# A change to a kernel

A Trainium2 kernel in raw Bass. Each change is traced through the code before it is run; then its result is given, and at the end why.

## The inputs

From the reference program:

~~~python
D_MODEL = 2048
BATCH = 1
SEQ = 256
DEPTH = 1
SSM_EXPAND = 2
D_INNER = SSM_EXPAND * D_MODEL
SSM_HEAD_DIM = 64
SSM_HEADS = D_INNER // SSM_HEAD_DIM
SSM_GROUPS = 8
SSM_STATE = 128
SSM_CONV = 4
SSM_CHUNK = 128
SSM_GN = SSM_GROUPS * SSM_STATE
SSM_CONV_DIM = D_INNER + 2 * SSM_GN
ATTN_HEADS = 32
ATTN_KV_HEADS = 4
ATTN_HEAD_DIM = 64
ATTN_GROUP = ATTN_HEADS // ATTN_KV_HEADS
ATTN_WIDTH = ATTN_HEADS * ATTN_HEAD_DIM
KV_WIDTH = ATTN_KV_HEADS * ATTN_HEAD_DIM
WINDOW = 128
N_BRANCH = 2
D_FF = 5632
FFN_CONV = 3
NORM_EPS = 1e-5
IN_SPLITS = (D_INNER, D_INNER + SSM_CONV_DIM, D_INNER + SSM_CONV_DIM + SSM_HEADS,
             D_INNER + SSM_CONV_DIM + SSM_HEADS + ATTN_WIDTH,
             D_INNER + SSM_CONV_DIM + SSM_HEADS + ATTN_WIDTH + KV_WIDTH,
             D_INNER + SSM_CONV_DIM + SSM_HEADS + ATTN_WIDTH + 2 * KV_WIDTH)
IN_PROJ_DIM = D_INNER + SSM_CONV_DIM + SSM_HEADS + ATTN_WIDTH + 2 * KV_WIDTH + N_BRANCH * D_MODEL
def setup_inputs(seed: int = 0) -> dict:
    key = jax.random.key(seed)
    ks = jax.random.split(key, 20)
    f32 = jnp.float32
    L = DEPTH
    def nrm(k, shape, scale):
        return jax.random.normal(k, shape, f32) * scale
    dt0 = jnp.exp(jax.random.uniform(ks[5], (L, SSM_HEADS), f32, np.log(1e-3), np.log(1e-1)))
    dt_bias = dt0 + jnp.log(-jnp.expm1(-dt0))
    return {
        'x': nrm(ks[0], (BATCH, SEQ, D_MODEL), 1.0),
        'attn_norm_w': 1.0 + nrm(ks[1], (L, D_MODEL), 0.02),
        'w_in': nrm(ks[2], (L, D_MODEL, IN_PROJ_DIM), D_MODEL ** -0.5),
        'ssm_conv_w': nrm(ks[3], (L, SSM_CONV, SSM_CONV_DIM), SSM_CONV ** -0.5),
        'ssm_conv_b': nrm(ks[4], (L, SSM_CONV_DIM), 0.02),
        'dt_bias': dt_bias,
        'a_log': jnp.log(jax.random.uniform(ks[6], (L, SSM_HEADS), f32, 1.0, 16.0)),
        'd_skip': 1.0 + nrm(ks[7], (L, SSM_HEADS), 0.02),
        'ssm_norm_w': 1.0 + nrm(ks[8], (L, D_INNER), 0.02),
        'attn_sinks': nrm(ks[9], (L, ATTN_HEADS), 0.5),
        'w_ssm_out': nrm(ks[10], (L, D_INNER, D_MODEL), D_INNER ** -0.5),
        'w_attn_out': nrm(ks[11], (L, ATTN_WIDTH, D_MODEL), ATTN_WIDTH ** -0.5),
        'w_o': nrm(ks[12], (L, D_MODEL, D_MODEL), D_MODEL ** -0.5),
        'ffn_norm_w': 1.0 + nrm(ks[13], (L, D_MODEL), 0.02),
        'w_ffn_in': nrm(ks[14], (L, D_MODEL, 2 * D_FF), D_MODEL ** -0.5),
        'ffn_conv_w': nrm(ks[15], (L, FFN_CONV, D_FF), FFN_CONV ** -0.5),
        'ffn_conv_b': nrm(ks[16], (L, D_FF), 0.02),
        'w_ffn_out': nrm(ks[17], (L, D_FF, D_MODEL), D_FF ** -0.5),
        'final_norm_w': 1.0 + nrm(ks[18], (D_MODEL,), 0.02),
    }
def setup_inputs(seed=0):
    import zlib
    import numpy as np
    out = dict(_drawn_inputs(seed))
    spreads = {}
    factors = {'attn_norm_w': 3.119,
     'ssm_conv_b': 3.874,
     'd_skip': 64.0,
     'ssm_norm_w': 5.382,
     'attn_sinks': 12.249,
     'ffn_norm_w': 3.886,
     'ffn_conv_b': 5.672,
     'final_norm_w': 8.07}
    for name, (base, spread) in spreads.items():
        noise = np.random.default_rng([zlib.crc32(name.encode()), seed]).standard_normal(out[name].shape)
        drawn = base * np.exp(spread * noise) if base else spread * noise
        out[name] = __import__('jax').numpy.asarray(drawn.astype(out[name].dtype))
    for name, factor in factors.items():
        out[name] = (out[name] * factor).astype(out[name].dtype)
    return out
~~~

## The kernel

This version passes the check below. Parts that the changes do not touch are left out, as marked.

~~~python
from contextlib import ExitStack
import concourse.bass as bass
from concourse import mybir
F32 = mybir.dt.float32
F32R = mybir.dt.float32r
ALU = mybir.AluOpType
ACT = mybir.ActivationFunctionType
AX = mybir.AxisListType
ds = bass.ds
P = 128
SEQ = 256
TT = SEQ // P
D = 2048
KD = D // P
DI = 4096
SH, HD = 64, 64
G, NS = 8, 128
HG = SH // G
GW = DI // G
# ... lines 20 to 23 left out
EPS = 1e-5
# ... lines 25 to 28 left out
C_C = C_B + G * NS
C_DT = C_C + G * NS
# ... lines 31 to 34 left out
SLOTS = 4
SLOT = 1024
# ... lines 37 to 41 left out
U_G, G_UN = U_DT + 1, 20
U_X, X_UN = U_G + G_UN * G, 16
U_Q, Q_UN = U_X + X_UN, 8
# ... lines 45 to 53 left out
J_X = J_G + 5 * G // 2
# ... lines 55 to 58 left out
H_X = H_G + 5 * G
# ... lines 60 to 69 left out
def build(nc, x, params, w_in, w_ssm, w_attn, w_o, w_fi, w_fo, fnorm, out):
    wv = {n: w.rearrange("(k p) n -> p k n", p=P)
          for n, w in (("in", w_in), ("ssm", w_ssm), ("attn", w_attn), ("o", w_o), ("fi", w_fi), ("fo", w_fo))}
    x_v = x.rearrange("(t p) d -> t p d", p=P)
    out_v = out.rearrange("(t p) d -> t p d", p=P)
    with ExitStack() as ctx:
        top = (nc.sbuf_base + 511) // 512 * 512
        end = nc.sbuf_usable_end
        def place(name, shape, at, dt=F32):
            size = 4
            for s in shape[1:]:
                size *= s
            assert at + size <= end, (name, at + size, end)
            return nc.alloc_sbuf_tensor_at(name, shape, dt, offset=at), (at + size + 31) // 32 * 32
        raw, top = place("raw", [P, SLOTS, SLOT], top)
        hi, top = place("hi", [P, SLOTS, SLOT], top, F32R)
        lo, top = place("lo", [P, SLOTS, SLOT], top, F32R)
        u_at = top
        uHL, top = place("uHL", [P, KD, 2, SEQ], top, F32R)
# ... lines 89 to 95 stand in the diff
        rstd1, top = place("rstd1", [P, TT], top)
        rb, top = place("rb", [P, TT, P], top)
        rt, top = place("rt", [P, SEQ], top)
        region = (top + 511) // 512 * 512
        KB, NA, NSM = 1024, 48, DI // P
        acts, _ = place("acts", [P, NA, SEQ], region)
        aL, _ = place("aL", [P, NA, SEQ], region, F32R)
        aHs, _ = place("aHs", [P, NSM, SEQ], region + 48 * KB, F32R)
        aHa, _ = place("aHa", [P, NA - NSM, SEQ], region + 80 * KB, F32R)
        mraw, _ = place("mraw", [P, TT, D], region + 96 * KB)
        sgs, tail = place("sgs", [P, TT, W5], region + 112 * KB)
        sga, _ = place("sga", [P, TT, W5], tail)
        x_tok, a = place("x_tok", [P, TT, D], region)
        xsq, a = place("xsq", [P, D // 2], a)
        lg, a = place("lg", [P, 4, 2, 3 * P], region + 80 * KB)
        kcur, a = place("kcur", [P, SEQ], a)
        vcur, a = place("vcur", [P, TT, HD], a)
        dist, a = place("dist", [P, 3 * P], a)
        nslope, a = place("nslope", [P, AH], a)
        stat, a = place("stat", [P, 4, 6, 4], a)
        assert a <= region + 96 * KB
        kdup, a = place("kdup", [P, KVH, SEQ], region + 96 * KB)
        vtok, a = place("vtok", [P, TT, KVH * HD], a)
        qT, a = place("qT", [P, 4, SEQ], a)
        pT, a = place("pT", [P, 2, 2 * 3 * P], a)
        assert a <= region + 112 * KB
# ... lines 122 to 128 stand in the diff
        sv, a = place("sv", [P, 6, SEQ], a)
        szb, a = place("szb", [P, 4, SEQ], a)
        xd, a = place("xd", [P, TT, GW], a)
        rows_b, a = place("rows_b", [P, HG, TT, P], a)
# ... lines 133 to 138 stand in the diff
        cs, _ = place("cs", [P, 2, SEQ], region + 112 * KB)
        disti, _ = place("disti", [P, 3 * P], region + 112 * KB, mybir.dt.int32)
        masks, a = place("masks", [P, 3, P], tail)
        triu = masks[:, 0, :]
        strict, a = place("strict", [P, P], a)
        dtt, a = place("dtt", [P, 2, TT, SH], a)
        acol, a = place("acol", [P, 3, SH], a)
        dch, a = place("dch", [P, DI // P], a)
        assert a <= region + 120 * KB
        hb, _ = place("hb", [P, 2, SEQ], region + 120 * KB)
        cum_rows = nc.dram_tensor("cum_rows", (G, HG * SEQ), F32, kind="Internal").ap()
        mH, a = place("mH", [P, KD, SEQ], region, F32R)
        mL, a = place("mL", [P, KD, SEQ], a, F32R)
        hH, a = place("hH", [P, KF, SEQ], region, F32R)
        hL, a = place("hL", [P, KF, SEQ], a, F32R)
        h1, a = place("h1", [P, TT, D], a)
        fw, a = place("fw", [P, D], a)
        gv, a = place("gv", [P, 2, SEQ], a)
        ht, a = place("ht", [P, 2, SEQ], a)
# ... lines 158 to 161 left out
        ps = ctx.enter_context(nc.psum_tensor("ps", [P, 8, 512], F32))
        A, B, M = 0, 2, 4
        def sem(name):
            return ctx.enter_context(nc.semaphore(name))
        raw_landed = [sem(f"raw_landed{i}") for i in range(SLOTS)]
        hi_ready, lo_ready, unit_used = sem("hi_ready"), sem("lo_ready"), sem("unit_used")
        pair_free = {A: sem("pair_a_free"), B: sem("pair_b_free")}
        x_landed = [sem(f"x_landed{j}") for j in range(4)]
        h1_landed = [sem(f"h1_landed{t}") for t in range(TT)]
        norm_landed, par_landed, fw_landed = sem("norm_landed"), sem("par_landed"), sem("fw_landed")
        ident_ready, consts_ready, squares_done = sem("ident_ready"), sem("consts_ready"), sem("squares_done")
        mean_ready, rstd_ready = sem("mean_ready"), sem("rstd_ready")
        panel_added, rb_ready, rt_turned = sem("panel_added"), sem("rb_ready"), sem("rt_turned")
        norm_turned, uh_ready, u_ready = sem("norm_turned"), sem("uh_ready"), sem("u_ready")
        dt_abs, dt_exp, dt_done, dt_turned, dtt_ready = (sem("dt_abs"), sem("dt_exp"), sem("dt_done"),
                                                         sem("dt_turned"), sem("dtt_ready"))
        cum_done, acol_ready, cum_stored = sem("cum_done"), sem("acol_ready"), sem("cum_stored")
        k_turned, kdup_ready, k_cur, v_cur = sem("k_turned"), sem("kdup_ready"), sem("k_cur"), sem("v_cur")
        q_scaled = sem("q_scaled")
        scores_done, logits_done, max_ready = sem("scores_done"), sem("logits_done"), sem("max_ready")
        exps_done, probs_ready, probs_turned, pt_ready = (sem("exps_done"), sem("probs_ready"),
                                                          sem("probs_turned"), sem("pt_ready"))
        pv_done, attn_out = sem("pv_done"), sem("attn_out")
        sv_ready, z_scaled, rows_landed, rows_used = sem("sv_ready"), sem("z_scaled"), sem("rows_landed"), sem("rows_used")
# ... lines 186 to 193 stand in the diff
        merged, m_turned, mh_ready, ml_ready = sem("merged"), sem("m_turned"), sem("mh_ready"), sem("ml_ready")
        gs_ready, fconv_first, fconv_done, gelu_ready = (
            sem("gs_ready"), sem("fconv_first"), sem("fconv_done"), sem("gelu_ready"))
        ht_ready, hh_ready, hl_ready = sem("ht_ready"), sem("hh_ready"), sem("hl_ready")
        tile0_done = sem("tile0_done")
        y_final, out_written = (sem("y_final_vector"), sem("y_final_scalar")), sem("out_written")
        def pcol(name, i=0, n=1):
            return par[:, ds(i + PC[name], n)]
        block = ctx.enter_context(nc.Block())
        @block.sync
        def _(sp):
            def load_x(j):
                for t in range(TT):
                    c = slice(j * W5, (j + 1) * W5)
                    sp.dma_start(x_tok[:, t, c], x_v[t][:, c]).then_inc(x_landed[j], 16)
            def load(s, d, src, kt, w):
                if s >= SLOTS:
                    sp.wait_ge(lo_ready, d + (s - SLOTS + 1))
# ... lines 212 to 236 left out
            def group(g, d):
                for i in range(4):
                    stream(U_G + i, d, "in", 8 * (i % 2), 8, g * NS + (C_B, C_C)[i // 2], P)
                columns(U_G + 4, d, "in", g * GW + C_X, KD)
                columns(U_G + 8, d, "in", g * GW + (C_X + W2), KD)
                columns(U_G + 12, d, "in", g * GW + C_Z, KD)
            def group_end(g, d):
                columns(U_G + 16, d, "in", g * GW + (C_Z + W2), KD)
            def row_load(g):
                sp.dma_start(rows_b[:].rearrange("p h c n -> p (h c n)"),
                             cum_rows[g:g + 1, :].to_broadcast([P, HG * SEQ])).then_inc(rows_landed, 16)
# ... lines 248 to 253 left out
            for g in range(1, G):
# ... lines 255 to 261 left out
            with sp.Fori(1, KVH) as q:
# ... lines 263 to 268 left out
            with sp.Fori(0, M_IT - 1) as m:
# ... lines 270 to 276 left out
            for j in range(1, 4):
                rows(U_O + 8 * j, 0, "o", j * W5, KD)
            sp.dma_start(fw[:], fnorm.to_broadcast([P, D])).then_inc(fw_landed, 16)
            with sp.Fori(0, F_IT) as f:
                d = f * F_UN
                columns(U_F, d, "fi", f * W2, KD)
                columns(U_F + 4, d, "fi", f * W2 + FF, KD)
            with sp.Fori(0, E_IT) as e:
                for j in range(2):
                    rows(U_E + (KF // 2) * j, e * E_UN, "fo", e * (2 * W5) + j * W5, KF)
            for t in range(TT):
                for j in range(2):
                    sp.wait_ge(y_final[j], t + 1)
                    sp.dma_start(out_v[t][:, OUT_COLS[j]], yw[:, t, OUT_COLS[j]]).then_inc(out_written, 16)
            sp.wait_ge(out_written, 16 * 2 * TT)
        @block.gpsimd
        def _(po):
            po.memset(ident[:], 0.0)
            po.drain()
# ... lines 296 to 302 stand in the diff
                po.memset(nslope[:, h:h + 1], -2.0 ** (-8.0 / AH * (h + 1)))
            po.iota(disti[:, 0:P], [[-1, P]], base=0, channel_multiplier=1)
            po.iota(disti[:, P:3 * P], [[-1, 2 * P]], base=P, channel_multiplier=1)
            po.drain()
            for i in (0, 2):
                po.affine_select(out=masks[:, i, :], in_=masks[:, i, :], compare_op=ALU.is_ge, fill=0.0,
                                 base=0, pattern=[[1, P]], channel_multiplier=-1)
            po.affine_select(out=strict[:], in_=strict[:], compare_op=ALU.is_ge, fill=0.0,
                             base=-1, pattern=[[-1, P]], channel_multiplier=1)
            po.tensor_copy(dist[:], disti[:])
            po.drain()
            po.affine_select(out=dist[:, 0:P], in_=dist[:, 0:P], compare_op=ALU.is_ge, fill=BIG,
                             base=0, pattern=[[-1, P]], channel_multiplier=1)
            po.affine_select(out=dist[:, P:3 * P], in_=dist[:, P:3 * P], compare_op=ALU.is_ge, fill=BIG,
                             base=P, pattern=[[-1, 2 * P]], channel_multiplier=1)
            po.drain()
            po.affine_select(out=dist[:, P:3 * P], in_=dist[:, P:3 * P], compare_op=ALU.is_ge, fill=BIG,
                             base=-1, pattern=[[1, 2 * P]], channel_multiplier=-1).then_inc(consts_ready, 1)
            def root(n, t0=0, t1=TT):
# ... lines 322 to 332 stand in the diff
                po.tensor_copy(vcur[:], vtok[:, :, ds(h * HD, HD)]).then_inc(v_cur, 1)
            def q_scaled_in(j, pair, n):
                po.wait_ge(pair_free[pair], n)
                q = qT[:, 2 * j:2 * j + 2, :]
                po.tensor_tensor(q, q, rt[:, None, :].to_broadcast([P, 2, SEQ]), ALU.mult).then_inc(q_scaled, 1)
            po.wait_ge(kdup_ready, 1)
            k_static(0)
            v_static(0)
            q_scaled_in(0, A, J_X + 1)
            q_scaled_in(1, B, J_X + 1)
            with po.Fori(1, KVH) as h:
                q_scaled_in(0, A, h + J_Q)
                po.wait_ge(scores_done, h * 4)
                k_static(h)
                q_scaled_in(1, B, h + J_Q)
                po.wait_ge(pv_done, h * 4)
                v_static(h)
            root(2)
            root(3, 0, 1)
            root(4, 1, 2)
        @block.scalar
        def _(act):
# ... lines 355 to 362 left out
            def x_squares(t, j):
                for i in range(2):
                    act.wait_ge(x_landed[2 * j + i], 16 * TT)
                act.drain()
                return act.activation(xsq[:], x_tok[:, t, j * (D // 2):(j + 1) * (D // 2)], ACT.Square,
                                      accum_out=ss[:, t, j:j + 1])
            def tile_hi(name, base, k):
                act.wait_ge(norm_turned, base + k + 1)
                act.activation(uHL[:, k, 0, :], ps[:, M + k % 4, 0:SEQ], ACT.Identity,
# ... lines 372 to 388 left out
            def dt_keep():
                act.wait_ge(unit_used, U_DT + 1)
                act.activation(hb[0:SH, 0], ps[0:SH, M + 1, SEQ:2 * SEQ], ACT.Copy)
                act.activation(hb[0:SH, 1], ps[SH:P, M + 1, 0:SEQ], ACT.Copy).then_inc(half_kept, 1)
# ... lines 393 to 406 left out
            def att_turned(h, i):
                act.wait_ge(probs_turned, h * 4 + (i + 1))
                act.activation(pT[:, i % 2], ps[:, M + 2:M + 4, :].rearrange("p b n -> p (b n)")[:, 0:6 * P],
                               ACT.Copy).then_inc(pt_ready, 1)
            def att_keep(h, i):
                act.wait_ge(pv_done, h * 4 + (i + 1))
                act.activation(acts[:, ds(h * 4 + (NSM + i), 1), :].rearrange("p a n -> p (a n)"),
                               ps[:, M + 3, SEQ:2 * SEQ], ACT.Copy).then_inc(attn_out, 1)
            def att_side(h, u, older=True, newer=True):
                if u == 1 and older:
# ... lines 417 to 419 left out
                if u == 3:
                    if older:
# ... lines 422 to 425 left out
                if u == 5:
                    if older:
# ... lines 428 to 454 left out
            def decays(k):
                act.drain()
# ... lines 457 to 466 left out
            def y_squares(k):
                act.wait_ge(y_gated, k + 1)
                act.activation(ysq[:], y[:], ACT.Square).then_inc(y_squared, 1)
# ... lines 470 to 504 left out
            def keys_side(u):
# ... lines 506 to 519 left out
                if u == 5:
                    act.wait_ge(k_turned, 1)
                    act.activation(kdup[:].rearrange("p (a h) n -> p a (h n)", a=2), ps[:, M + 2:M + 4, :],
                                   ACT.Copy, scale=HD ** -0.5).then_inc(kdup_ready, 1)
                if u == 15:
                    act.wait_ge(cum_done, 1)
                    act.activation(acol[:].rearrange("p a n -> p (a n)"), ps[:, M + 1, 0:3 * SH], ACT.Copy)
                    act.activation(act_rows[:], ps[0:SH, M + 1, SEQ:2 * SEQ], ACT.Copy).then_inc(acol_ready, 1)
            group(0, 0, 0, keys_side)
            group(1, 1, 0, lambda u: ssd_side(0, u))
            with act.Fori(1, G // 2) as it:
# ... lines 531 to 538 left out
            for u in range(X_UN):
# ... lines 540 to 549 left out
                ssd_side(G - 1, u, 13)
# ... lines 551 to 553 left out
            def q_block(h, body, older=True):
                for u in range(Q_UN):
                    hi_of(U_Q + u, h * Q_UN)
                    if u == 2 and older:
# ... lines 558 to 562 left out
            def first_head(u):
                if u == 0:
                    gate(sgs, A, U_X + X_UN, sgs_ready)
                if u == 7:
                    act.wait_ge(y_kept, G)
                att_side(0, u, older=False)
            q_block(0, first_head, older=False)
# ... lines 570 to 574 left out
            with act.Fori(1, KVH - 1) as h:
# ... lines 576 to 585 left out
            for u in range(M_UN):
# ... lines 587 to 599 left out
                elif u < 14:
                    act.drain()
                    attn_hi(u - 10)
                merge_gates(0, u)
            with act.Fori(1, M_IT - 1) as m:
# ... lines 605 to 608 left out
            def merged_hi(i):
                act.wait_ge(m_turned, i + 1)
                act.activation(mH[:, 4 * i:4 * i + 4, :], ps[:, M:M + 4, 0:SEQ],
# ... lines 612 to 622 left out
            def square_panel(n, j):
                act.wait_ge(panel_added, n)
                for t in range(TT):
                    act.drain()
# ... lines 627 to 666 left out
            with act.Fori(1, F_IT) as f:
# ... lines 668 to 694 left out
            for t in range(TT):
                act.wait_ge(panel_added, 8 + t)
                act.drain()
                act.activation(sqo[:], h1[:, t, 3 * W5:D], ACT.Square, accum_out=ss[:, t, 3:4]).then_inc(squares_done, 1)
                act.wait_ge(rstd_ready, 3 + t)
                act.activation(yw[:, t, OUT_COLS[1]], yw[:, t, OUT_COLS[1]], ACT.Copy,
                               scale=rstd[:, t:t + 1]).then_inc(y_final[1], 1)
        @block.vector
        def _(ve):
            def lo_of(s, d):
                ve.wait_ge(hi_ready, d + (s + 1))
                ve.tensor_tensor(lo[:, s % SLOTS, :], raw[:, s % SLOTS, :], hi[:, s % SLOTS, :].bitcast(F32),
                                 ALU.subtract).then_inc(lo_ready, 1)
            def mean(n, t0=0, t1=TT):
                ve.tensor_reduce(ssum[:, t0:t1, None], ss[:, t0:t1, 0:n], op=ALU.add, axis=AX.X)
                ve.drain()
                ve.tensor_scalar(ssum[:, t0:t1], ssum[:, t0:t1], 1.0 / D, EPS, ALU.mult, ALU.add).then_inc(mean_ready, 1)
            def tile_lo(name, base, k):
                ve.wait_ge(uh_ready, base + k + 1)
                ve.scalar_tensor_tensor(out=uHL[:, k, 1, :], in0=ps[:, M + k % 4, 0:SEQ], scalar=pcol(name, k),
                                        in1=uHL[:, k, 0, :].bitcast(F32), op0=ALU.mult,
                                        op1=ALU.subtract).then_inc(u_ready, 1)
# ... lines 717 to 727 left out
            def spread(n):
                ve.wait_ge(rstd_ready, n)
                ve.tensor_copy(rb[:], rstd[:, :, None].to_broadcast([P, TT, P])).then_inc(rb_ready, 1)
            def take_rt(n):
                ve.wait_ge(rt_turned, n)
                ve.tensor_copy(rt[:], ps[:, M, 0:SEQ])
                ve.drain()
            def halves(dst, pair, n):
                ve.wait_ge(half_kept, n)
                ve.tensor_tensor(dst, ps[:, pair:pair + 2, 0:SEQ], hb[:], ALU.add).then_inc(pair_free[pair], 1)
            def scaled(dst, pair, n):
                halves(dst, pair, n)
                ve.drain()
                return ve.tensor_tensor(dst, dst, rt[:, None, :].to_broadcast([P, 2, SEQ]), ALU.mult)
# ... lines 742 to 744 left out
            ve.tensor_copy(rstd1[:], rstd[:])
            ve.drain()
            spread(1)
            ve.wait_ge(hi_ready, U_DT + 1)
            ve.tensor_tensor(dt_hl[:, :, 1, :], raw[:, U_DT % SLOTS, :].rearrange("p (k n) -> p k n", n=SH),
                             dt_hl[:, :, 0, :].bitcast(F32), ALU.subtract).then_inc(lo_ready, 1)
            W = lambda i: dtw[:, i, :]
            def dt_take():
                ve.wait_ge(half_kept, 1)
                ve.wait_ge(par_landed, 16)
                ve.tensor_tensor(W(0), ps[0:SH, M + 1, 0:SEQ], hb[0:SH, 0], ALU.add)
                ve.drain()
                ve.tensor_tensor(W(0), W(0), hb[0:SH, 1], ALU.add)
                ve.drain()
                ve.tensor_tensor(W(0), W(0), rt[0:SH, :], ALU.mult)
                ve.drain()
                ve.tensor_scalar(W(0), W(0), par[0:SH, PC["dt_bias"]:PC["dt_bias"] + 1], None, ALU.add)
                ve.drain()
                ve.scalar_tensor_tensor(out=W(1), in0=W(0), scalar=-1.0, in1=W(0), op0=ALU.mult,
                                        op1=ALU.max).then_inc(dt_abs, 1)
                ve.tensor_scalar(W(2), W(0), 0.0, None, ALU.max)
            def atanh_start():
                ve.wait_ge(dt_exp, 1)
                ve.tensor_scalar(W(3), W(1), 2.0, None, ALU.add)
                ve.drain()
                ve.reciprocal(W(4), W(3))
                ve.drain()
                ve.tensor_tensor(W(3), W(1), W(4), ALU.mult)
                ve.drain()
                ve.tensor_tensor(W(4), W(3), W(3), ALU.mult)
                ve.drain()
                ve.tensor_scalar(W(5), W(4), 1.0 / 17, None, ALU.mult)
                ve.drain()
            def atanh_terms(*ns):
                for n in ns:
                    ve.scalar_tensor_tensor(out=W(5), in0=W(5), scalar=1.0 / n, in1=W(4), op0=ALU.add, op1=ALU.mult)
                    ve.drain()
            def dt_end():
                ve.scalar_tensor_tensor(out=W(5), in0=W(5), scalar=1.0, in1=W(3), op0=ALU.add, op1=ALU.mult)
                ve.drain()
                ve.scalar_tensor_tensor(out=W(0), in0=W(5), scalar=2.0, in1=W(2), op0=ALU.mult, op1=ALU.add)
                ve.drain()
                ve.tensor_scalar(W(6), W(0), dtw[:, 7, 0:1], -1.0, ALU.mult, ALU.mult).then_inc(dt_done, 1)
            ve.wait_ge(consts_ready, 1)
            def dt_side(u):
# ... lines 790 to 800 left out
                if u == 13:
                    ve.wait_ge(dt_turned, 1)
                    ve.tensor_copy(dtt[:].rearrange("p a c n -> p (a c n)"), ps[:, M, 0:2 * TT * SH]).then_inc(dtt_ready, 1)
# ... lines 804 to 810 left out
            def att_logits(h, i):
                S = stat[:, i]
                ve.wait_ge(scores_done, h * 4 + (i + 1))
                for j in range(2):
                    last = ve.scalar_tensor_tensor(out=lg[:, i, j, :], in0=dist[:],
                                                   scalar=nslope[:, ds(h * HK + (2 * i + j), 1)],
                                                   in1=ps[:, M + j, 0:3 * P], op0=ALU.mult, op1=ALU.add)
                last.then_inc(logits_done, 1)
                ve.drain()
                mx = pairs(S[:, 0, :])
                ve.tensor_reduce(mx[:, :, 0:1], lg[:, i, :, 0:P], op=ALU.max, axis=AX.X)
                ve.tensor_reduce(mx[:, :, 1:2], lg[:, i, :, P:3 * P], op=ALU.max, axis=AX.X)
                ve.drain()
                sink = par[:, ds(h * HK + (PC["sinks"] + 2 * i), 2)][:, :, None].to_broadcast([P, 2, 2])
                ve.tensor_tensor(pairs(S[:, 4, :]), mx, sink, ALU.max)
                ve.drain()
                ve.tensor_scalar(S[:, 1, :], S[:, 4, :], -1.0, None, ALU.mult)
                ve.tensor_tensor(pairs(S[:, 2, :]), sink, pairs(S[:, 4, :]), ALU.subtract).then_inc(max_ready, 1)
            def att_probs(h, i):
                S = stat[:, i]
                ve.wait_ge(exps_done, h * 4 + (i + 1))
                ve.tensor_tensor(S[:, 4, :], S[:, 3, :], S[:, 2, :], ALU.add)
                ve.drain()
                ve.reciprocal(S[:, 5, :], S[:, 4, :])
                ve.drain()
                r = pairs(S[:, 5, :])
                ve.tensor_tensor(lg[:, i, :, 0:P], lg[:, i, :, 0:P], r[:, :, 0:1].to_broadcast([P, 2, P]), ALU.mult)
                ve.tensor_tensor(lg[:, i, :, P:3 * P], lg[:, i, :, P:3 * P], r[:, :, 1:2].to_broadcast([P, 2, 2 * P]),
                                 ALU.mult).then_inc(probs_ready, 1)
            def att_first(h, u, older=True):
                if u in (0, 2) and older:
# ... lines 842 to 844 left out
            def att_side(h, u, older=True):
                if u == 0 and older:
# ... lines 847 to 851 left out
            def conv_rest(n0, tiles):
                ve.wait_ge(conv_first, n0 + 2)
                for tap in range(TAPS - 1):
                    sh = TAPS - 1 - tap
                    for i, (slot, ch) in enumerate(tiles):
                        last = ve.scalar_tensor_tensor(out=cv[:, slot, sh:SEQ], in0=cs[:, i, 0:SEQ - sh],
                                                       scalar=pcol("conv_w", ch * TAPS + tap), in1=cv[:, slot, sh:SEQ],
                                                       op0=ALU.mult, op1=ALU.add)
                        if tap == TAPS - 2 and i == 1:
                            last.then_inc(conv_done, 1)
                    ve.drain()
# ... lines 863 to 882 left out
            def bc(t):
                return t[:, :, None].to_broadcast([P, HG, HD])
# ... lines 885 to 890 left out
            def ssd_inputs(k):
                ve.wait_ge(bc_done, k + 1)
                ve.tensor_tensor(cbm[:].rearrange("p a n -> p (a n)"), ps[:, M, 0:3 * P],
                                 masks[:].rearrange("p a n -> p (a n)"), ALU.mult)
                for c in range(TT):
                    ve.tensor_tensor(heads(xd[:, c, :]), heads(xd[:, c, :]), bc(dtt[:, 0, c, ds(k * HG, HG)]),
                                     ALU.mult)
            def ssd_blocks(k, half):
                if half == 0:
                    ve.wait_ge(decay_ready, k + 1)
                d = dec[:, 4 * half:4 * half + 4].rearrange("p h c n -> p h (c n)")
                m = cbm[:].rearrange("p c n -> p (c n)")[:, None, :].to_broadcast([P, 4, 3 * P])
                ve.tensor_tensor(d, d, m, ALU.mult).then_inc(g_ready, 1)
            def ssd_skip(k):
                ve.wait_ge(y_done, k + 1)
                for i in range(4):
                    o = (i % 2) * SEQ
                    last = ve.scalar_tensor_tensor(out=y[:, i, :], in0=sv[:, i, :], scalar=dch[:, ds(k * 4 + i, 1)],
                                                   in1=ps[:, M + 1 + i // 2, o:o + SEQ], op0=ALU.mult, op1=ALU.add)
                last.then_inc(y_skipped, 1)
            def ssd_gate(k):
                ve.wait_ge(sz_ready, k + 1)
# ... lines 913 to 937 stand in the diff
                    x_turn(k, u - 3)
                if u == at["inputs"]:
                    ve.drain()
                    ssd_inputs(k)
                    ve.drain()
                if u == at["low"]:
                    ssd_blocks(k, 0)
                if u == at["high"]:
                    ssd_blocks(k, 1)
                if u == at["skip"]:
                    ssd_skip(k)
                    ve.drain()
                if u == at["gate"]:
                    ssd_gate(k)
# ... lines 952 to 958 stand in the diff
                for odd in range(2):
                    g = it * 2 + odd
                    group(g, odd, it, lambda u: ssd_side(g - 1, u))
            LAST_STEPS = dict(inputs=6, low=7, high=8, skip=11, gate=12, sum=13, mean=15)
            for u in range(X_UN):
                lo_of(U_X + u, 0)
                if u == 2:
                    gate_scaled_z(G - 1, 1, 0, 1)
                ssd_side(G - 1, u, LAST_STEPS)
                if u == 6:
# ... lines 969 to 975 stand in the diff
                    halves(qT[:, 0:2, :], A, h * 2 + (H_Q + 1))
            def q_rest(h, u):
                if u == 2:
                    ve.wait_ge(scores_done, h * 4)
                    halves(qT[:, 2:4, :], B, h * 2 + H_Q)
            def branch_lo(n, dst, src, h):
                ve.wait_ge(ah_ready, n)
                ve.tensor_tensor(dst, src, h.bitcast(F32), ALU.subtract).then_inc(al_ready, 1)
            for u in range(Q_UN):
                att_first(0, u, older=False)
                lo_of(U_Q + u, 0)
                if u == 1:
                    ssd_scale(G - 1)
                q_first(0, u)
                att_side(0, u, older=False)
            with ve.Fori(1, KVH - 1) as h:
                for u in range(Q_UN):
                    att_first(h, u)
# ... lines 994 to 1000 left out
            def merge_ssm(m, d, u):
                if u == 18:
                    ve.wait_ge(unit_used, d + (U_M + 16))
                    ve.wait_ge(sgs_ready, m * TT + TT)
                    ve.tensor_tensor(mraw[:, :, ds(m * W5, W5)], ps[:, A:A + 2, :], sgs[:], ALU.mult) \
                        .then_inc(pair_free[A], 1)
            def merge_attn(m, done):
                ve.wait_ge(unit_used, done)
                ve.wait_ge(sga_ready, m * TT + TT)
                ve.tensor_tensor(sga[:], ps[:, A:A + 2, :], sga[:], ALU.mult).then_inc(pair_free[A], 1)
                ve.drain()
                ve.tensor_tensor(mraw[:, :, ds(m * W5, W5)], mraw[:, :, ds(m * W5, W5)], sga[:], ALU.add) \
# ... lines 1013 to 1033 left out
            with ve.Fori(1, M_IT - 1) as m:
# ... lines 1035 to 1039 left out
            def merged_lo(i):
                ve.wait_ge(mh_ready, i + 1)
                ve.tensor_tensor(mL[:, 4 * i:4 * i + 4, :], ps[:, M:M + 4, 0:SEQ],
                                 mH[:, 4 * i:4 * i + 4, :].bitcast(F32), ALU.subtract).then_inc(ml_ready, 1)
# ... lines 1044 to 1055 left out
            def add_panel(done, pair, j):
                ve.wait_ge(unit_used, done)
                cols = slice(j * W5, (j + 1) * W5)
                ve.tensor_tensor(h1[:, :, cols], h1[:, :, cols], ps[:, pair:pair + 2, :], ALU.add).then_inc(panel_added, 1)
# ... lines 1060 to 1080 left out
            def gate_rest(f):
                ve.wait_ge(fconv_first, f * 2 + 2)
                for tap in range(FTAPS - 1):
                    sh = FTAPS - 1 - tap
                    for i in range(2):
                        last = ve.scalar_tensor_tensor(out=gv[:, i, sh:SEQ], in0=gs[:, i, 0:SEQ - sh],
                                                       scalar=pcol("ffn_conv_w", f * (2 * FTAPS) + (i * FTAPS + tap)),
                                                       in1=gv[:, i, sh:SEQ], op0=ALU.mult, op1=ALU.add)
                    if tap < FTAPS - 2:
                        ve.drain()
                last.then_inc(fconv_done, 1)
            def h_of(f):
                scaled(ht[:], B, f * 2 + (H_F + 2))
                ve.drain()
                ve.wait_ge(gelu_ready, f + 1)
                ve.tensor_tensor(ht[:], ht[:], gv[:], ALU.mult).then_inc(ht_ready, 1)
            def h_lo(f):
                ve.wait_ge(hh_ready, f + 1)
                ve.tensor_tensor(hL[:, ds(f * 2, 2), :], ht[:], hH[:, ds(f * 2, 2), :].bitcast(F32),
                                 ALU.subtract).then_inc(hl_ready, 1)
# ... lines 1101 to 1108 left out
            with ve.Fori(1, F_IT) as f:
# ... lines 1110 to 1124 left out
            def weighted(j):
                cols = slice(j * W5, (j + 1) * W5)
                return ve.tensor_tensor(yw[:, :, cols], h1[:, :, cols],
                                        fw[:, None, cols].to_broadcast([P, TT, W5]), ALU.mult)
# ... lines 1129 to 1140 left out
            for t in range(TT):
# ... lines 1142 to 1145 left out
                ve.tensor_tensor(h1[:, t, cols], h1[:, t, cols], ps[:, B + t, :], ALU.add).then_inc(panel_added, 1)
                ve.drain()
                ve.tensor_tensor(yw[:, t, cols], h1[:, t, cols], fw[:, cols], ALU.mult)
# ... lines 1149 to 1151 left out
                ve.tensor_scalar(yw[:, t, OUT_COLS[0]], yw[:, t, OUT_COLS[0]], rstd[:, t:t + 1], None,
                                 ALU.mult).then_inc(y_final[0], 1)
        @block.tensor
        def _(pe):
# ... lines 1156 to 1195 left out
            def turn_norm(src, base, k):
                if base + k >= 4:
                    pe.wait_ge(u_ready, base + k - 3)
                for t in range(TT):
                    last = pe.transpose(ps[:, M + k % 4, t * P:(t + 1) * P], src[:, t, k * P:(k + 1) * P], ident[:])
# ... lines 1201 to 1208 left out
            def turn_rstd(n):
                pe.wait_ge(rb_ready, n)
                for t in range(TT):
                    last = pe.transpose(ps[:, M, t * P:(t + 1) * P], rb[:, t, :], ident[:])
                last.then_inc(rt_turned, 1)
            def keep_busy(n):
                for _ in range(n):
                    pe.transpose(ps[:, B, 0:P], ident[:], ident[:])
# ... lines 1217 to 1225 left out
            for k in range(KD):
                last = pe.matmul(ps[:, M + 1, :], dt_hl[:, k].rearrange("p a n -> p (a n)"),
# ... lines 1228 to 1230 left out
            def turn_dt():
                pe.wait_ge(dt_done, 1)
                for a, w in ((0, 0), (1, 6)):
                    for c in range(TT):
                        o = (a * TT + c) * SH
                        last = pe.transpose(ps[:, M, o:o + SH], dtw[:, w, c * P:(c + 1) * P], ident[0:SH, 0:SH])
                last.then_inc(dt_turned, 1)
            def turn_keys():
                pe.wait_ge(pair_free[B], 1)
                for h in range(KVH):
                    for t in range(TT):
                        o = (h % 2) * SEQ + t * P
                        src = ktok[:, t, h].rearrange("p a d -> p (a d)")
                        last = pe.transpose(ps[:, M + 2 + h // 2, o:o + P], src, ident[:])
                last.then_inc(k_turned, 1)
            def cumulate():
                pe.wait_ge(dtt_ready, 1)
                ad = [dtt[:, 1, c, :] for c in range(TT)]
                for i, (w, c) in enumerate(((triu, 0), (triu, 1), (strict[:], 0))):
                    pe.matmul(ps[:, M + 1, i * SH:(i + 1) * SH], w, ad[c], start=True, stop=True)
                for c in range(TT):
                    last = pe.matmul(ps[0:SH, M + 1, SEQ + c * P:SEQ + (c + 1) * P], ad[c], triu, start=True, stop=True)
# ... lines 1253 to 1255 left out
            def scores(h, i):
# ... lines 1257 to 1262 left out
                for blk, cols, keys in ((0, slice(0, P), slice(0, P)), (1, slice(P, 3 * P), slice(0, SEQ))):
                    for j in range(2):
                        r = slice(j * HD, j * HD + HD)
                        last = pe.matmul(ps[:, M + j, cols], qT[r, i, blk * P:(blk + 1) * P], kcur[r, keys],
                                         start=True, stop=True)
                last.then_inc(scores_done, 1)
            def turn_probs(h, i):
# ... lines 1270 to 1272 left out
                else:
                    pe.wait_ge(y_kept, G)
                for j in range(2):
                    for c in range(3):
                        o = (3 * j + c) * P
                        last = pe.transpose(ps[:, M + 2 + o // 512, o % 512:o % 512 + P],
                                            lg[:, i, j, c * P:(c + 1) * P], ident[:])
                last.then_inc(probs_turned, 1)
            def values(h, i):
# ... lines 1282 to 1284 left out
                for j in range(2):
                    r = slice(j * HD, j * HD + HD)
                    p = pT[:, i % 2, j * 3 * P:(j + 1) * 3 * P]
                    pe.matmul(ps[r, M + 3, SEQ:2 * SEQ], vcur[:, 0, :], p[:, 0:SEQ], start=True, stop=False)
                    last = pe.matmul(ps[r, M + 3, SEQ + P:2 * SEQ], vcur[:, 1, :], p[:, SEQ:3 * P], start=False, stop=True)
                last.then_inc(pv_done, 1)
            def att_before(h, u, older=True):
                if u == 0:
                    if older:
                        values(h - 1, 2)
                    scores(h, 0)
                if u == 1 and older:
                    turn_probs(h - 1, 3)
                if u == 2:
                    if older:
# ... lines 1300 to 1310 left out
                    scores(h, 3)
                if u == 7:
                    turn_probs(h, 2)
            def b_dot_c(k, first=False):
                pe.wait_ge(sv_ready, k + 1)
                if not first:
                    pe.wait_ge(y_skipped, k)
                pe.matmul(ps[:, M, 0:2 * P], sv[:, 4, 0:P], sv[:, 5, :], start=True, stop=True)
                pe.matmul(ps[:, M, 2 * P:3 * P], sv[:, 4, P:SEQ], sv[:, 5, P:SEQ], start=True, stop=True) \
                    .then_inc(bc_done, 1)
            def y_of(k):
                for i in range(4):
                    if i % 2 == 0:
                        pe.wait_ge(g_ready, k * 2 + (1 + i // 2))
                    for j in range(2):
                        h, r = 2 * i + j, slice(j * HD, (j + 1) * HD)
                        out, c = ps[r, M + 1 + i // 2, (i % 2) * SEQ:(i % 2 + 1) * SEQ], slice(h * HD, (h + 1) * HD)
                        pe.matmul(out, xd[:, 0, c], dec[:, h, 0:2, :].rearrange("p c n -> p (c n)"), start=True, stop=False)
                        last = pe.matmul(out[:, P:SEQ], xd[:, 1, c], dec[:, h, 2, :], start=False, stop=True)
# ... lines 1330 to 1347 stand in the diff
                    y_of(k)
                if u == at[2]:
                    mean_y(k)
            def keys_after(u):
                if u == 1:
                    turn_keys()
                if u == 9:
                    turn_dt()
                if u == 12:
                    cumulate()
            def group(g, odd, it, after):
                for u in range(G_UN):
                    q = 5 * odd + u // 4
                    pair = (A, B)[q % 2]
                    if u % 4 == 0:
                        job(pair, it * 5 + (q // 2 + J_G))
                    if u < 4:
                        columns(U_G + u, g * G_UN, pair + u // 2, KD, 8 * (u % 2), 8, w=P)
                    else:
                        columns(U_G + u, g * G_UN, pair, KD, 4 * (u % 4), 4)
                    after(u)
            group(0, 0, 0, keys_after)
            pe.wait_ge(kdup_ready, 1)
            pe.wait_ge(acol_ready, 1)
            group(1, 1, 0, lambda u: ssd_after(0, u, older=False))
            with pe.Fori(1, G // 2) as it:
                for odd in range(2):
                    g = it * 2 + odd
                    group(g, odd, it, lambda u: ssd_after(g - 1, u))
            def quarter(s, d, u, pair, n):
                if u == 0:
                    job(pair, n)
                columns(s + u, d, pair, KD, 4 * u, 4)
            def eighth(s, d, u, pair, xs=U, k=KD):
                rows(s + u, d, pair, xs, k, 2 * u)
            for u in range(X_UN):
                if u < 8:
                    quarter(U_X + u - u % 4, 0, u % 4, (A, B)[u // 4], J_X)
                else:
                    if u == 8:
# ... lines 1388 to 1395 stand in the diff
                    pe.wait_ge(sgs_ready, TT)
                quarter(U_Q + u - u % 4, 0, u % 4, (A, B)[u // 4], J_Q)
            with pe.Fori(1, KVH - 1) as h:
                for u in range(Q_UN):
                    att_before(h, u)
                    quarter(U_Q + u - u % 4, h * Q_UN, u % 4, (A, B)[u // 4], h + J_Q)
            SSM, ATT = (aHs, aL[:, 0:NSM, :]), (aHa, aL[:, NSM:NA, :])
            def merge(d, m, u, first=False):
                if u == 0:
                    job(A, m * 2 + J_M)
                if u == 16 and first:
                    job(B, J_M)
                elif u == 16:
                    pe.wait_ge(sgs_ready, m * TT + TT)
                if u == 24:
                    job(A, m * 2 + (J_M + 1))
                if u == 32:
                    pe.wait_ge(sga_ready, m * TT + TT)
                if u < 16:
# ... lines 1415 to 1435 left out
            with pe.Fori(1, M_IT - 1) as m:
                for u in range(M_UN):
                    merge(m * M_UN, m, u)
            def turn_merged(i):
# ... lines 1440 to 1442 left out
                for k in range(4 * i, 4 * i + 4):
                    for t in range(TT):
                        last = pe.transpose(ps[:, M + k % 4, t * P:(t + 1) * P], mraw[:, t, k * P:(k + 1) * P], ident[:])
# ... lines 1446 to 1480 left out
            with pe.Fori(1, F_IT) as f:
# ... lines 1482 to 1505 left out
def kernel(**inputs):
# ... lines 1507 to 1514 left out
    params = np.ascontiguousarray(np.concatenate([
# ... lines 1516 to 1519 left out
        np.broadcast_to(a["d_skip"], (P, SH)), np.broadcast_to(a["attn_sinks"], (P, AH))], axis=1))
# ... lines 1521 to 1531 left out
~~~

## The check

Each version is built for the chip and then run in the instruction-level simulator with its race detector on. The run must end, and the outputs must be finite and agree with the reference within bounds. A version can fail by a data race, a semaphore race, a deadlock, NaN or inf, wrong values, a read of memory that it has not written, or a refusal by the build. The simulator fills memory that was never written with NaN and refuses most reads of bytes that still belong to an earlier tile.

## Change 1, to the kernel above

~~~diff
--- before.py
+++ after.py
@@ -89,7 +89,6 @@
         par, top = place("par", [P, PW], top)
         ident, top = place("ident", [P, P], top)
         neghalf, top = place("neghalf", [P, TT], top)
-        inv_w, top = place("inv_w", [P, TT], top)
         ss, top = place("ss", [P, TT, 4], top)
         ssum, top = place("ssum", [P, TT], top)
         rstd, top = place("rstd", [P, TT], top)
@@ -122,7 +121,7 @@
         dt_hl, _ = place("dt_hl", [P, KD, 2, SH], region + 32 * KB, F32R)
         dec, a = place("dec", [P, HG, 3, P], region + 32 * KB)
         cbm, a = place("cbm", [P, 3, P], a)
-        ysum, a = place("ysum", [P, SEQ], a)
+        mean_w, a = place("mean_w", [P, P], a, F32R)
         act_rows, a = place("act_rows", [SH, SEQ], a)
         assert a <= region + 48 * KB
         cv, a = place("cv", [P, 6, SEQ], region + 48 * KB)
@@ -133,6 +132,9 @@
         y, a = place("y", [P, 4, SEQ], a)
         assert a <= region + 80 * KB
         ysq, a = place("ysq", [P, 4, SEQ], region + 80 * KB)
+        ymH, b = place("ymH", [P, SEQ], a, F32R)
+        ymL, b = place("ymL", [P, SEQ], b, F32R)
+        y_rt, b = place("y_rt", [P, SEQ], b)
         ktok, a = place("ktok", [P, TT, KVH, 2, HD], region + 80 * KB)
         dtw, a = place("dtw", [SH, 8, SEQ], a)
         assert a <= region + 92 * KB
@@ -186,8 +188,7 @@
         conv_first, conv_done, sz_ready = sem("conv_first"), sem("conv_done"), sem("sz_ready")
         decay_ready, bc_done, g_ready = sem("decay_ready"), sem("bc_done"), sem("g_ready")
         y_done, y_skipped, y_gated, y_squared = sem("y_done"), sem("y_skipped"), sem("y_gated"), sem("y_squared")
-        y_summed, y_meaned, y_mean_ready, y_rstd = sem("y_summed"), sem("y_meaned"), sem("y_mean_ready"), sem("y_rstd")
-        y_spread, y_rt, y_kept = sem("y_spread"), sem("y_rt"), sem("y_kept")
+        y_summed, y_meaned, y_kept = sem("y_summed"), sem("y_meaned"), sem("y_kept")
         ah_ready, al_ready = sem("ah_ready"), sem("al_ready")
         half_kept, cs_ready = sem("second_half_kept"), sem("cs_ready")
         sgs_ready, sga_ready = sem("sgs_ready"), sem("sga_ready")
@@ -296,7 +297,7 @@
             po.affine_select(out=ident[:], in_=ident[:], compare_op=ALU.not_equal, fill=1.0,
                              base=0, pattern=[[-1, P]], channel_multiplier=1).then_inc(ident_ready, 1)
             po.memset(neghalf[:], -0.5)
-            po.memset(inv_w[:], 1.0 / GW)
+            po.memset(mean_w[:], 1.0 / GW)
             po.memset(masks[:], 1.0)
             po.memset(strict[:], 1.0)
             for h in range(AH):
@@ -322,11 +323,6 @@
                 po.wait_ge(mean_ready, n)
                 po.tensor_tensor(rstd[:, t0:t1], ssum[:, t0:t1], neghalf[:, t0:t1], ALU.pow).then_inc(rstd_ready, 1)
             root(1)
-            def y_root(k):
-                po.wait_ge(y_mean_ready, k + 1)
-                po.tensor_tensor(rstd[:], ssum[:], neghalf[:], ALU.pow).then_inc(y_rstd, 1)
-            with po.Fori(0, G) as g:
-                y_root(g)
             def k_static(h):
                 po.tensor_copy(kcur[:], kdup[:, ds(h, 1), :].rearrange("p a n -> p (a n)")).then_inc(k_cur, 1)
             def v_static(h):
@@ -913,25 +909,24 @@
                 ve.tensor_tensor(y[:], y[:], szb[:], ALU.mult).then_inc(y_gated, 1)
             def ssd_sum(k):
                 ve.wait_ge(y_squared, k + 1)
-                ve.tensor_reduce(ysum[:, :, None], ysq[:].rearrange("p i n -> p n i"), op=ALU.add, axis=AX.X) \
-                    .then_inc(y_summed, 1)
-            def ssd_mean(k):
+                ve.tensor_tensor(ysq[:, 0:2, :], ysq[:, 0:2, :], ysq[:, 2:4, :], ALU.add)
+                ve.drain()
+                ve.tensor_tensor(ysq[:, 2, :], ysq[:, 0, :], ysq[:, 1, :], ALU.add)
+                ve.drain()
+                ve.tensor_copy(ymH[:], ysq[:, 2, :])
+                ve.drain()
+                ve.tensor_tensor(ymL[:], ysq[:, 2, :], ymH[:].bitcast(F32), ALU.subtract).then_inc(y_summed, 1)
+            def ssd_root(k):
                 ve.wait_ge(y_meaned, k + 1)
-                ve.tensor_scalar(ssum[:], ps[:, M + 3, SEQ:SEQ + TT], EPS, None, ALU.add).then_inc(y_mean_ready, 1)
-            def ssd_spread(k):
-                ve.wait_ge(y_rstd, k + 1)
-                ve.tensor_copy(rb[:], rstd[:, :, None].to_broadcast([P, TT, P])).then_inc(y_spread, 1)
+                ve.tensor_scalar(y_rt[:], ps[:, M + 3, 0:SEQ], EPS, -0.5, ALU.add, ALU.pow)
             def ssd_scale(k):
-                ve.wait_ge(y_rt, k + 1)
                 for i in range(4):
                     last = ve.scalar_tensor_tensor(out=acts[:, ds(k * 4 + i, 1), :].rearrange("p a n -> p (a n)"),
                                                    in0=y[:, i, :], scalar=pcol("ssm_norm", k * 4 + i),
-                                                   in1=ps[:, M + 3, 0:SEQ], op0=ALU.mult, op1=ALU.mult)
+                                                   in1=y_rt[:], op0=ALU.mult, op1=ALU.mult)
                 last.then_inc(y_kept, 1)
             STEPS = dict(inputs=6, low=8, high=9, skip=12, gate=13, sum=17, mean=19)
             def ssd_side(k, u, at=STEPS, older=True):
-                if u == 0 and older:
-                    ssd_spread(k - 1)
                 if u == 3 and older:
                     ssd_scale(k - 1)
                 if 3 <= u < 7:
@@ -952,7 +947,7 @@
                 if u == at["sum"]:
                     ssd_sum(k)
                 if u == at["mean"]:
-                    ssd_mean(k)
+                    ssd_root(k)
             group(0, 0, 0, dt_side)
             group(1, 1, 0, lambda u: ssd_side(0, u, older=False))
             with ve.Fori(1, G // 2) as it:
@@ -969,7 +964,6 @@
                     halves(qT[:, 0:2, :], A, H_X + 1)
                 if u == 10:
                     halves(qT[:, 2:4, :], B, H_X + 2)
-            ssd_spread(G - 1)
             def q_first(h, u):
                 if u == 6:
                     ve.wait_ge(scores_done, h * 4 + 2)
@@ -1330,18 +1324,9 @@
                 last.then_inc(y_done, 1)
             def mean_y(k):
                 pe.wait_ge(y_summed, k + 1)
-                for t in range(TT):
-                    last = pe.matmul(ps[:, M + 3, SEQ + t:SEQ + t + 1], ysum[:, t * P:(t + 1) * P], inv_w[:, 0:1],
-                                     start=True, stop=True)
-                last.then_inc(y_meaned, 1)
-            def turn_root(k):
-                pe.wait_ge(y_spread, k + 1)
-                for t in range(TT):
-                    last = pe.transpose(ps[:, M + 3, t * P:(t + 1) * P], rb[:, t, :], ident[:])
-                last.then_inc(y_rt, 1)
+                pe.matmul(ps[:, M + 3, 0:SEQ], mean_w[:], ymH[:], start=True, stop=False)
+                pe.matmul(ps[:, M + 3, 0:SEQ], mean_w[:], ymL[:], start=False, stop=True).then_inc(y_meaned, 1)
             def ssd_after(k, u, older=True, at=(2, 9, 16)):
-                if u == 0 and older:
-                    turn_root(k - 1)
                 if u == at[0]:
                     b_dot_c(k, not older)
                 if u == at[1]:
@@ -1388,8 +1373,6 @@
                         job(A, J_X + 1)
                     eighth(U_X + 8, 0, u - 8, A)
                 ssd_after(G - 1, u, at=(2, 8, 13))
-                if u == X_UN - 1:
-                    turn_root(G - 1)
             for u in range(Q_UN):
                 att_before(0, u, older=False)
                 if u == 0:
~~~

### Trace

1. Hunks in order.
   - `inv_w` is dropped.
   - `ysum` becomes `mean_w` ([P,P], F32R), which shifts `act_rows`.
   - `ymH`, `ymL`, `y_rt` are placed after `ysq`.
   - Semaphores `y_mean_ready`, `y_rstd`, `y_spread`, `y_rt` go.
   - GpSimd memsets `mean_w` and loses the `y_root` loop.
   - Vector: `ssd_sum` becomes two adds, a copy and a subtract. `ssd_mean` becomes `ssd_root`, `ssd_spread` goes, and `ssd_scale` reads SBUF `y_rt`.
   - The mean step calls `ssd_root`, and the `ssd_spread(G - 1)` after the X loop goes.
   - Tensor: `mean_y` is two F32R matmuls into bank M+3, columns 0:256. `turn_root` and its two calls go.

2. Space. `dec` is 8*3*128*4 = 12288 bytes, `cbm` 1536, `mean_w` 512, `act_rows` 1024. The sum is 15360, below 16384. `mean_w` sits at region + 46592..47104. `dt_hl` ends at region + 40 KB and `x_tok` plus `xsq` at 20 KB, so neither touches it. `acts` slots 45 and 46 overlap `mean_w` and `act_rows`. Slot 45 is written by `att_keep(3, 1)`, long after `mean_y(7)` on the tensor queue. No conflict.

3. The three new tiles start at region + 84 KB: `ymH` 84-85, `ymL` 85-86, `y_rt` 86-87. `ktok` occupies 80-84 and `dtw` 84-92, so they lie on `dtw` rows 0, 1 and 2. Does a `dtw` read remain? `turn_dt` reads rows 0 and 6, and Vector waits `dt_turned` at u = 13 of group 0. `ymH` is first written at u = 17 of group 1. Closed.

4. `lg` covers 80-92 KB at 3 KB per i: `lg[1]` covers `ymH` and `ymL`, `lg[2]` covers `y_rt`. The tensor reads of `ymH`/`ymL` for k = 7 end before `y_meaned` 8, which `ssd_root(7)` awaits. `ssd_scale(7)` reads `y_rt` at Q unit 1. `att_logits(0, 2)` needs `scores_done` 3 and comes later on Vector; its exact unit is left out. Nothing here points to an overwrite.

5. `mean_w` before first read: the memset precedes several drains and `consts_ready`. Vector waits `consts_ready` before `dt_side`, then increments `y_summed`, which the tensor queue awaits. Closed. All its values are 1/512, exact, and GW = 512 = 4 tiles * 128 partitions. Each output column is therefore the channel mean, repeated on all 128 partitions, which is the layout `ssd_scale` needs.

6. PSUM bank M+3. `start=True` then `start=False` on one 256-column output is one group: the first clears the bits and overwrites, the second adds, as the Trainium skill's PSUM page states. 256 fp32 columns fit in a bank. Can `mean_y(k+1)` meet the `ssd_root(k)` read? It waits `y_summed >= k+2`, incremented by a Vector instruction after that read. `y_of` uses M+1 and M+2. The first `turn_probs` waits `y_kept` G. Closed.

7. `ssd_sum`. The first add reads ysq 0:4 and writes 0:2; a drain; the second writes slot 2; a drain; the copy to `ymH`; a drain; the subtraction. Each read after write has its drain. `ymH` for k+1 is rewritten only after Vector has waited `y_meaned` k+1. ScalarE rewrites `ysq` after `y_gated` k+2, incremented later on Vector. Closed.

8. The removed GpSimd loop had delayed `k_static(0)` and `v_static(0)` past group 7. They now run as soon as `kdup_ready` is 1. `kcur` is at 92-93 KB and `vcur` follows, beyond `dtw`. Is `vtok` written by then? `turn_keys` waits `pair_free[B]` 1; the evacuation lines are left out. A release of the pair would follow the reads of both K and V, so nothing printed breaks it. The `pair_free` waits on q still gate `q_scaled_in`.

9. Removed waits in front of other accesses: `b_dot_c` keeps `y_skipped`, `ssd_skip` keeps `y_done`, `ssd_scale`'s read of `y` is ordered by `y_gated` to `y_squared`. `rstd` and `ssum` have no other user in the SSD phase. No harm.

10. `y_rt` is written by `ssd_root` on Vector and read by `ssd_scale` on Vector, with no increment on the write and no drain in either function. Formerly the scale read PSUM behind the wait on the `y_rt` semaphore. What lies between now? In the groups, root is at u = 19 and scale at u = 3 of the next group. The group body is left out and may drain, as `scaled` does.

11. The last trip is printed better. `LAST_STEPS` puts `ssd_root(7)` at X unit 15. After it in that unit neither `if u == 6` nor `if u == 10` fires. Q unit 0: `att_first(0, 0, older=False)` skips its printed branch, and `lo_of(U_Q)` issues one subtract. `q_first` starts with `if u == 6`; `att_side` skips `u == 0 and older`. Q unit 1: another `lo_of`, then `ssd_scale(7)`. No printed drain separates them. A few lines of `att_first` and `att_side` are left out, yet the unit-0 branches shown are the `older` ones.

12. Does a semaphore close it? The `lo_of` waits are on `hi_ready`. ScalarE's conversion of U_Q+1 depends on slots freed by units up to U_X+13, whose Vector increments `lo_ready` precede `ssd_root(7)`. That chain carries nothing issued after the write. The Trainium skill's VectorE page says the hardware's automatic drain does not make a same-engine read after write safe, and that a semaphore or one intervening op removed the stale read in measurement. Two subtracts do intervene here, so silicon might be right. A detector that demands an explicit order would not count them.

13. The surrounding code suggests such a demand: `ssd_skip(k)` is followed by `ve.drain()` although `lo_of` of the next unit stands before `ssd_gate`, and ScalarE drains before each reuse of its square scratch.

14. Weighing: layout, arithmetic, bank use and cross-engine waits close. Pow on Vector and an F32R memset on GpSimd have no rule against them, with some residual risk. The riskiest access is the `y_rt` read in `ssd_scale(G - 1)`, with no printed drain or semaphore after the write. The forecast is a data race on `y_rt`, with a pass as the alternative if an intervening op or an unprinted drain suffices.

Verdict before the run: it fails with a data race (chance of passing: 42 in 100).

### Result

The version was refused by the build.

~~~text
AssertionError: memset: ap has dtype dt.float32r, which MEMSET cannot write (the compiler back end fails NEFF generation with NCC_IXCG864, an ISA check); memset a float32 bitcast of the access pattern instead, ap.bitcast(dt.float32), which fills it with the constant's float32 bits (a float32r matmul truncates the low 12 mantissa bits of whatever the tile holds)
  line 1512, in kernel: build(nc, *args, out)
  line 293, in build: @block.gpsimd
  line 300, in _: po.memset(mean_w[:], 1.0 / GW)
~~~

## Trying a fix

The build refuses `po.memset(mean_w[:], 1.0 / GW)`, line 300 of the GpSimd block: the access pattern has dtype float32r, which MEMSET cannot write. Change 1 set this off in two places. It placed `mean_w` as F32R, and it replaced the memset of `inv_w`, which had the default F32, by one of `mean_w`. Step 14 wrongly saw no rule against it. The repair can write the same bytes through a float32 view and leave the tile F32R, as `mean_y` multiplies it with F32R operands. The value is 1/512, a power of two, so the low 12 mantissa bits that the matmul truncates are zero. The other printed memsets write `ident`, `neghalf`, `masks`, `strict` and `nslope`, none of them F32R, so this call alone needs the view.

~~~diff
--- before.py
+++ after.py
@@ -298,5 +298,5 @@
                              base=0, pattern=[[-1, P]], channel_multiplier=1).then_inc(ident_ready, 1)
             po.memset(neghalf[:], -0.5)
-            po.memset(mean_w[:], 1.0 / GW)
+            po.memset(mean_w[:].bitcast(F32), 1.0 / GW)
             po.memset(masks[:], 1.0)
             po.memset(strict[:], 1.0)
~~~

The float32 view removes the refused dtype; address, size and value stay, and the order through `consts_ready` still holds. No tile, wait or count is added. What the refusal may have hidden is the access of steps 10 to 13: `ssd_scale` reads `y_rt` with no printed drain after `ssd_root`. A left-out drain in Q unit 0 or 1 could order it. That doubt leaves the outcome near even. Chance of passing: 50 in 100.

The patched version was refused by the build.

~~~text
DOES NOT COMPILE: (TensorScalarPtr: I-4568)Source Kernel "kernel:"File "kernel.py",line 921 [INTERNAL_ERROR] [NCC_IXCG864] ISA check failed
 6# 0x00005616DF70359B in bin/walrus_driver
[cut]
~~~

### A second try, on top of the first

The first fault is gone: the memset is no longer named. Its patch held, and a second refusal that it hid now shows. Line 921, counted from the printed hunk, is the `tensor_scalar` of `ssd_root`, refused by an ISA check; the message is cut and names no operand. The earlier kernel ran a Vector `tensor_scalar` on the same PSUM bank with `EPS` and `ALU.add`; change 1 added `-0.5` and `ALU.pow`, so the Vector power is likely what is refused. Every other printed power is a GpSimd `tensor_tensor` with `neghalf`. GpSimd cannot read PSUM, so here Vector keeps the add into `y_rt`, GpSimd raises it in SBUF, and a semaphore each way orders them. The second one also gives `ssd_scale` the order that step 10 missed.

~~~diff
--- before.py
+++ after.py
@@ -190,4 +190,5 @@
         y_done, y_skipped, y_gated, y_squared = sem("y_done"), sem("y_skipped"), sem("y_gated"), sem("y_squared")
         y_summed, y_meaned, y_kept = sem("y_summed"), sem("y_meaned"), sem("y_kept")
+        y_mean_ready, y_rstd = sem("y_mean_ready"), sem("y_rstd")
         ah_ready, al_ready = sem("ah_ready"), sem("al_ready")
         half_kept, cs_ready = sem("second_half_kept"), sem("cs_ready")
@@ -324,4 +325,9 @@
                 po.tensor_tensor(rstd[:, t0:t1], ssum[:, t0:t1], neghalf[:, t0:t1], ALU.pow).then_inc(rstd_ready, 1)
             root(1)
+            def y_root(k):
+                po.wait_ge(y_mean_ready, k + 1)
+                po.tensor_tensor(y_rt[:], y_rt[:], neghalf[:, 0:1].to_broadcast([P, SEQ]), ALU.pow).then_inc(y_rstd, 1)
+            with po.Fori(0, G) as g:
+                y_root(g)
             def k_static(h):
                 po.tensor_copy(kcur[:], kdup[:, ds(h, 1), :].rearrange("p a n -> p (a n)")).then_inc(k_cur, 1)
@@ -919,6 +925,7 @@
             def ssd_root(k):
                 ve.wait_ge(y_meaned, k + 1)
-                ve.tensor_scalar(y_rt[:], ps[:, M + 3, 0:SEQ], EPS, -0.5, ALU.add, ALU.pow)
+                ve.tensor_scalar(y_rt[:], ps[:, M + 3, 0:SEQ], EPS, None, ALU.add).then_inc(y_mean_ready, 1)
             def ssd_scale(k):
+                ve.wait_ge(y_rstd, k + 1)
                 for i in range(4):
                     last = ve.scalar_tensor_tensor(out=acts[:, ds(k * 4 + i, 1), :].rearrange("p a n -> p (a n)"),
~~~

Vector keeps only the add, a form that passed before, and the power returns to GpSimd. Both semaphores count 8 over G groups. `ssd_root(k)` precedes `ssd_scale(k)` on Vector, so no wait forms a cycle, and `k_static(0)` again follows group 7 as in the passing kernel. `ssd_root(k + 1)` overwrites `y_rt` after Vector waited for GpSimd. Two semaphores return where four had gone. The remaining risk is a refusal or race in parts not yet reached. Chance of passing: 80 in 100.

The patched version passed the check.

The run confirms the whole patch for the check (it was not run on a chip): the float32 view was accepted, and with the Vector power gone the build passes. The patch cures both refusals. It gives up the Vector power and the early `k_static(0)`, which again follows the GpSimd loop. The first forecast guessed at left-out drains; the second fault was another, and neither semaphore was tested alone.

## Why change 1 failed

Two rules of the build decide the case, both from its ISA check. MEMSET cannot write float32r; before the change the memset filled `inv_w`, an F32 tile. The weight survives the truncation in a float32r matmul because 1/512 is 2^-9, whose mantissa bits are all zero.

The second rule is narrower in what the runs show: the Vector `tensor_scalar` of `ssd_root`, with an add of `EPS` and then a power of `-0.5` on a PSUM input, is refused, and the same add without the power is accepted. That `ALU.pow` is the refused part is the reading that fits both results. Before the change `ssd_mean` only added on Vector, and `y_root` took the power on GpSimd in SBUF.

The first traceback ends in the `@block.gpsimd` body, which stands before the Vector block, so the first refusal came before that instruction was built.

On a chip. The build refuses this version, so no program exists and nothing reaches a chip.

The trace in hindsight. Step 14 went wrong. What step 5 says is true, but it tested the memset of `mean_w` for timing and value only, though step 1 had recorded `F32R`. Step 14 then let both faults through, because pow on Vector and an F32R memset "have no rule against them", which closes a check on the absence of a rule.

The printed code gave a warning for each. Every printed memset of the passing kernel targets a default F32 tile (`ident`, `neghalf`, `inv_w`, `masks`, `strict`, `nslope`); `mean_w` was the first F32R tile that a printed memset filled. Both printed powers of that kernel, in `root` and `y_root`, were GpSimd operations.

The `y_rt` race forecast in steps 10 to 14 was never run, since the build refused each version that had it. Whether the former lines would have been reported is open. In the patched version `ssd_root` increments `y_mean_ready` and `ssd_scale` waits on `y_rstd`, so the read has an explicit order. The byte sums of steps 2 to 4 recount correctly.

To carry over. When a constant tile is F32R, check that the instruction filling it may write float32r: a memset needs a float32 bitcast, and the constant should survive the loss of the low 12 mantissa bits. When an operation moves to another engine, look for a printed use of it there, and do not take a missing rule for permission.
